# A change to a kernel

A Trainium2 kernel in raw Bass. Each change is traced through the code before it is run; then its result is given, and at the end why.

## The inputs

From the reference program:

~~~python
D_MODEL = 1024
BATCH = 1
SEQ = 512
DEPTH = 1
F32 = jnp.float32
EPS = 1e-6
MEM_LEN = 256
GRID_W = 64
CONV_W = 3
ML_HEADS = 4
ML_HEAD_DIM = 128
ML_WIDTH = ML_HEADS * ML_HEAD_DIM
ML_CHUNK = 64
NA_HEADS = 8
NA_HEAD_DIM = 64
NA_WIDTH = NA_HEADS * NA_HEAD_DIM
NA_WIN_ROWS_MAX = 8
NA_WIN_COLS = 16
XA_HEADS = 4
XA_HEAD_DIM = 128
XA_WIDTH = XA_HEADS * XA_HEAD_DIM
N_BRANCHES = 3
D_FF = 2816
IN_SPLITS = (ML_WIDTH, ML_WIDTH, ML_WIDTH, ML_WIDTH, 4 * ML_HEADS, 3 * NA_WIDTH, XA_WIDTH, N_BRANCHES * D_MODEL)
IN_WIDTH = sum(IN_SPLITS)
NEG_INIT = -1e30
DEPTH_2 = 2
N_A = DEPTH_2 // 2
N_B = DEPTH_2 - N_A
N_HEADS = 16
HEAD_DIM = D_MODEL // N_HEADS
Q_BLOCK = 128
_drawn_inputs = setup_inputs
def setup_inputs(seed=0):
    out = dict(first_inputs(seed))
    for name, value in second_inputs(seed + 1).items():
        if name != "x":
            out[name + "_2"] = value
    return out
def setup_inputs(seed=0):
    import zlib
    import numpy as np
    out = dict(_drawn_inputs(seed))
    spreads = {}
    factors = {'b_ml_igate': 8.0,
     'b_ml_conv': 7.156,
     'ml_norm_g': 2.826,
     'na_rpb': 5.397,
     'mem_norm_g': 8.0,
     'b_merge_gate': 8.0,
     'b_ffn_conv': 4.186,
     'attn_norm_2': 3.394,
     'ffn_norm_2': 5.395,
     'kv_norm_2': 28.728,
     'k_norm_2': 32.707,
     'q_norm_2': 27.253}
    for name, (base, spread) in spreads.items():
        noise = np.random.default_rng([zlib.crc32(name.encode()), seed]).standard_normal(out[name].shape)
        drawn = base * np.exp(spread * noise) if base else spread * noise
        out[name] = __import__('jax').numpy.asarray(drawn.astype(out[name].dtype))
    for name, factor in factors.items():
        out[name] = (out[name] * factor).astype(out[name].dtype)
    return out
~~~

## The kernel

This version passes the check below. Parts that the changes do not touch are left out, as marked.

~~~python
import numpy as np
import concourse.bass as bass
from concourse import mybir
F32 = mybir.dt.float32
F32R = mybir.dt.float32r
ALU = mybir.AluOpType
ACT = mybir.ActivationFunctionType
AX = mybir.AxisListType
P = 128
D = 1024
KB = D // P
S = 512
TB = S // P
M = 256
MB = M // P
F = 2816
FB = F // P
NSLOT = 4
UW = KB * P
EPS = 1e-6
NEG = -1e30
ML_H, XA_H, FA_PAIRS, NA_PAIRS = 4, 4, 8, 4
GRID = 64
RPB_R, RPB_C = 15, 31
RPB_W = GRID - 16 + RPB_C + GRID - 16
DOWN_KC = (8, 7, 7)
_COLS = [("mix_g", KB), ("mem_g", KB), ("mlc0", 8), ("mlc1", 8), ("mlc2", 8), ("mlb", 8), ("mlg", 4),
# ... lines 28 to 31 left out
COL, NCOL = {}, 0
# ... lines 33 to 35 left out
SLOTS = []
# ... lines 37 to 54 left out
UNITS = [u for u, _ in SLOTS if u is not None]
UIDX = {u: n for n, u in enumerate(UNITS)}
NATT = len(UNITS)
BIAS_AFTER = {("naq", 0): 0, ("naq", 1): 1, ("naq", 3): 2, ("mlq", 0): 3}
STEPS = [s for _, s in SLOTS if s is not None and s[0] in ("xa", "na")]
SIDX = {s: n for n, s in enumerate(STEPS)}
LEV = {}
VEV = {}
PRE, EXTRA = [], []
GATE_T = SLOTS.index((("gate", 0), ("xa", 0, 3)))
# ... lines 65 to 68 left out
    if _prev is not None and _prev[0] in ("memv", "nav", "mlv"):
# ... lines 70 to 80 left out
U, O = {}, {}
# ... lines 82 to 86 left out
UM, OM = U["merge"] - 6, O["merge"] - 6
FA_L = 7
# ... lines 89 to 92 left out
NUNITS = _u
HALF = ("mlq", "mlk", "mlo", "mg")
SPL = {"mem": 0, "x": 8, "out": 16, "down0": 24, "aout": 32, "down1": 40, "bout": 48}
NORM = {"mem": 0, "x": 1, "out": 2, "down0": 3, "aout": 4, "down1": 5, "bout": 6}
def two_blocks(nc, A, out):
    base = (nc.sbuf_base + 63) // 64 * 64
    top = [base]
    def fixed(name, shape, dt=F32):
        t = nc.alloc_sbuf_tensor_at(name, shape, dt, offset=top[0])
        n = 4
        for d in shape[1:]:
            n *= d
        top[0] += (n + 31) // 32 * 32
        return t
    X = fixed("X", [P, KB, S])
    XH = fixed("XH", [P, KB, S], F32R)
    XL = fixed("XL", [P, KB, S], F32R)
    RAW = fixed("RAW", [P, NSLOT, UW])
    WH = fixed("WH", [P, NSLOT, UW], F32R)
    WL = fixed("WL", [P, NSLOT, UW], F32R)
    R = fixed("R", [P, S])
    RM = fixed("RM", [P, M])
    SS = fixed("SS", [P, S])
    SQ = fixed("SQ", [P, S])
    TA = fixed("TA", [P, S])
    TC = fixed("TC", [P, S])
    TD = fixed("TD", [P, S])
    TE = fixed("TE", [P, S])
    ONES = fixed("ONES", [P, P])
    BLK = fixed("BLK", [P, P])
    IDN = fixed("IDN", [P, P])
    LO = fixed("LO", [P, P])
    UP = fixed("UP", [P, P])
    PAR = fixed("PAR", [P, NCOL])
    HB = fixed("HB", [P, 24])
    UT = fixed("UT", [P, TB, 64])
    EPSC = fixed("EPSC", [P, 2])
    GE = fixed("GE", [P, KB])
    MX = fixed("MX", [P, 2])
    NX = fixed("NX", [P, 2])
    RS = fixed("RS", [P, 2])
    RI = fixed("RI", [P, 2])
    zone = top[0]
    assert zone + 91 * 1024 <= nc.sbuf_usable_end, (zone, nc.sbuf_usable_end)
    def at(name, kib, shape, dt=F32):
        n = 4
        for d in shape[1:]:
            n *= d
        assert kib * 1024 + n <= 91 * 1024
        return nc.alloc_sbuf_tensor_at(name, shape, dt, offset=zone + int(kib * 1024))
    NM = at("NM", 90, [P, 2, P])
    Y = at("Y", 0, [P, 12, S])
    MEMT = at("MEMT", 0, [P, KB, M])
    SX = at("SX", 24, [P, 2, S])
    PT = at("PT", 28, [P, 2, S])
    PB = at("PB", 32, [P, 3, S])
    ZERO = at("ZERO", 32, [P, M])
    GU = at("GU", 34, [64, 2, S])
    Q = at("Q", 38, [P, 2, S])
    K = at("K", 42, [P, 2, S])
    V = at("V", 46, [P, 2, TB, P])
    SO = at("SO", 50, [P, 2, S])
    XQ = at("XQ", 38, [P, 4, S])
    MK = at("MK", 46, [P, 4, M])
    MV = at("MV", 50, [P, MB, 4 * P])
    GT = at("GT", 54, [64, 4, S])
    UE = at("UE", 54, [P, ML_H, 4, S])
    MH = at("MH", 62, [P, KB, M], F32R)
    ML = at("ML", 70, [P, KB, M], F32R)
    QN = at("QN", 62, [P, 2, S])
    KN = at("KN", 66, [P, 2, S])
    VN = at("VN", 70, [P, 2, TB, P])
    BN = at("BN", 74, [P, 2, 2, 14, GRID])
    FI = at("FI", 54, [P, 2, S])
    EG = at("EG", 76, [P, 6, S])
    YH = at("YH", 24, [P, 12, S], F32R)
    YL = at("YL", 48, [P, 12, S], F32R)
    GH = at("GH", 0, [P, KB, S], F32R)
    GL = at("GL", 72, [P, KB, S], F32R)
    FH = at("FH", 0, [P, FB, S], F32R)
    FL = at("FL", 44, [P, FB, S], F32R)
    AH = at("AH", 0, [P, KB, S], F32R)
    AL = at("AL", 16, [P, KB, S], F32R)
    FQ = at("FQ", 32, [P, 2, S])
    FK = at("FK", 36, [P, 2, S])
    FV = at("FV", 40, [P, 2, TB, P])
    FG = at("FG", 44, [P, 2, S])
    FX = at("FX", 48, [P, 2, S])
    FP = at("FP", 52, [P, 2, S])
    CB = at("CB", 56, [P, 2, 2, S])
    FY = at("FY", 64, [P, KB, S])
    FC = at("FC", 80, [16, 3, S])
    NMR = at("NMR", 86, [P, 2, P], F32R)
    IDR = at("IDR", 87, [P, P], F32R)
    UE_AT = (0, 3, 2, 1)
    bank = [nc.alloc_psum_tensor(f"bank{b}", [P, S], F32) for b in range(8)]
    LB = bank[0:2]
    SB = bank[2:4]
    TRB = bank[4:6]
    OB = bank[6:8]
    NB = bank[7]
    gates_d = nc.dram_tensor("gates_scratch", [2, 64, S], F32, kind="Internal").ap()
    fc_d = nc.dram_tensor("forget_scratch", [16, S], F32, kind="Internal").ap()
    sem = nc.alloc_semaphore
    raw_full = [sem(f"raw_full{s}") for s in range(NSLOT)]
    hi_ready, lo_ready, unit_done = sem("hi_ready"), sem("lo_ready"), sem("unit_done")
    lin_free = sem("lin_free")
    par_ready = sem("par_ready")
    x_in, par_in, mem_in, consts, masks = [sem(f"x_in{h}") for h in range(4)], sem("par_in"), sem("mem_in"), sem("consts"), sem("masks")
    sq_ready, split_ready = sem("sq_ready"), sem("split_ready")
    fin_sum = sem("fin_sum")
    norm_sum, r_ready = sem("norm_sum"), sem("r_ready")
    epi_done, half_act, v_src, v_ready = sem("epi_done"), sem("half_act"), sem("v_src"), sem("v_ready")
    extra_full = sem("extra_full")
    s_full, s_read, mx_ready, p_exp, p_ready = (sem(n) for n in ("s_full", "s_read", "mx_ready", "p_exp", "p_ready"))
    t_full, t_out, pv_done, o_free = sem("t_full"), sem("t_out"), sem("pv_done"), sem("o_free")
    bias_in = [sem("bias_in0"), sem("bias_in1")]
    bias_ready = sem("bias_ready")
    gate_dve, gate_act, gates_out, ue_in = sem("gate_dve"), sem("gate_act"), sem("gates_out"), sem("ue_in")
    e_arg, e_ready, ms_full, ms_read, mp_ready, mpv_done, nd_free = (
        sem(n) for n in ("e_arg", "e_ready", "ms_full", "ms_read", "mp_ready", "mpv_done", "nd_free"))
    h_ready, h_sq, h_sum, h_rs, y_arg, y_done = (sem(n) for n in ("h_ready", "h_sq", "h_sum", "h_rs", "y_arg", "y_done"))
    yh_ready, y_ready = sem("yh_ready"), sem("y_ready")
    mg_arg, mg_act, mrg, mrg_hi, mrg_lo = (sem(n) for n in ("mg_arg", "mg_act", "mrg", "mrg_hi", "mrg_lo"))
    conv_ready, glu_ready, ff_ready, ffh_ready, ffl_ready = (
        sem(n) for n in ("conv_ready", "glu_ready", "ff_ready", "ffh_ready", "ffl_ready"))
    a_ready, ah_ready, al_ready = sem("a_ready"), sem("ah_ready"), sem("al_ready")
    fgate_dve, fgate_act, fc_out = sem("fgate_dve"), sem("fgate_act"), sem("fc_out")
    cb_in = [sem("cb_in0"), sem("cb_in1")]
    q_raw, q_sq, q_sum, q_rs, fg_ready = (sem(n) for n in ("q_raw", "q_sq", "q_sum", "q_rs", "fg_ready"))
    f_src, f_trs, f_v, f_g, f_th, f_epi = (sem(n) for n in ("f_src", "f_trs", "f_v", "f_g", "f_th", "f_epi"))
    fs_full, fs_read, fmx, fp_exp, fp_ready, ft_full, ft_out, fpv, fo_free, fy = (
        sem(n) for n in ("fs_full", "fs_read", "fmx", "fp_exp", "fp_ready", "ft_full", "ft_out", "fpv", "fo_free",
                         "fy"))
    oh_ready, ol_ready = sem("oh_ready"), sem("ol_ready")
    out_done = sem("out_done")
    def col(name, n=0, rows=slice(0, P)):
        return PAR[rows, bass.ds(COL[name] + n, 1)]
    def blk(t, n):
        return t[:, bass.ds(n, 1), :].rearrange("p o s -> p (o s)")
    block = nc.Block()
    block.__enter__()
    @block.sync
    def _(sp):
        def load(u0, j, i, per, src, width):
            s = (u0 + j) % NSLOT
            if u0 + j >= NSLOT:
                sp.wait_ge(lo_ready, i * per + (u0 + j - NSLOT + 1))
            sp.dma_start(RAW[:, s, 0:width], src).then_inc(raw_full[s], 16)
        def stream(name, w, iters, per):
            with sp.Fori(0, iters) as i:
                for j in range(per):
                    load(U[name], j, i, per, w[bass.ds(i * per + j, 1), :, :].rearrange("o p n -> p (o n)"), UW)
        def stream_down(name, w):
            with sp.Fori(0, 2) as i:
                for j in range(12):
                    k0 = sum(DOWN_KC[:j % 3]) * P
                    kw = DOWN_KC[j % 3] * P
                    load(U[name], j, i, 12,
                         w[bass.ds(i * 4 + j // 3, 1), :, k0:k0 + kw].rearrange("o p n -> p (o n)"), kw)
        sp.dma_start(PAR[:], A["par"]).then_inc(par_in, 16)
        sp.dma_start(MEMT[:], A["mem"]).then_inc(mem_in, 16)
        for u in range(NATT):
            load(0, u, 0, 0, A["w_att"][u, :, :], UW)
            if u < 4:
                sp.dma_start(X[:, 2 * u:2 * u + 2, :], A["x"][:, 2 * u:2 * u + 2, :]).then_inc(x_in[u], 16)
            if UNITS[u] in BIAS_AFTER:
                p = BIAS_AFTER[UNITS[u]]
                if p == 0:
                    sp.wait_ge(unit_done, 8)
                if p >= 2:
                    sp.wait_ge(s_read, 2 * (SIDX[("na", p - 2, 3)] + 1))
                sp.dma_start(BN[:, p % 2, :, :, :], A["rpb"][p, :, :, :, :]).then_inc(bias_in[p % 2], 16)
            heads = {("mlq", 1): (0,), ("mlq", 2): (1, 2, 3)}.get(UNITS[u], ())
            if heads:
# ... lines 268 to 295 left out
        for p in range(FA_PAIRS + 1):
            for j in range(4):
                if p < FA_PAIRS:
                    load(U["fa"], 4 * p + j, 0, 0, A["w_fa"][4 * p + j, :, :], UW)
                if p >= 1 and j == 1:
                    pp = p - 1
# ... lines 302 to 311 left out
        for n in range(KB):
            sp.wait_ge(lin_free, O["down2"] + n + 3)
            sp.dma_start(out[n, :, :], X[:, n, :]).then_inc(out_done, 16)
        sp.wait_ge(out_done, 16 * KB)
    @block.gpsimd
    def _(pool):
        def lo(u0, j, i, per):
            s = (u0 + j) % NSLOT
            pool.wait_ge(hi_ready, i * per + (u0 + j + 1))
            nc.gpsimd.tensor_tensor(WL[:, s, :], RAW[:, s, :], WH[:, s, :].bitcast(F32), ALU.subtract)\
                .then_inc(lo_ready, 1)
        def los(name, iters, per):
            with pool.Fori(0, iters) as i:
                for j in range(per):
                    lo(U[name], j, i, per)
        for t, v in ((ONES, 1.0), (BLK, 0.0), (IDN, 0.0), (LO, 1.0), (UP, 1.0), (NM, 0.0), (EPSC, EPS), (ZERO, 0.0)):
            nc.gpsimd.memset(t[:], v).then_inc(consts, 1)
        pool.wait_ge(consts, 8)
# ... lines 330 to 382 left out
    def _(act):
        A_ = nc.scalar.activation
        def hi(u0, j, i, per):
            if not isinstance(i, int) or u0 + j + i * per < NUNITS:
                s = (u0 + j) % NSLOT
                act.wait_ge(raw_full[s], i * (16 * per // NSLOT) + 16 * ((u0 + j) // NSLOT + 1))
                if u0 + j >= NSLOT:
                    act.wait_ge(unit_done, i * per + (u0 + j - NSLOT + 1))
                A_(WH[:, s, :], RAW[:, s, :], ACT.Copy).then_inc(hi_ready, 1)
        AHEAD = 3
        LN_EXP = "natural_log_exp_and_others"
        def split(src, n, name, g, dst, width=S):
            c = SPL[name] + n
            if c >= 2:
                act.wait_ge(split_ready, c - 1)
            A_((SQ, TE)[c % 2][:, 0:width], src, ACT.Square)
            A_(dst, src, ACT.Identity, scale=g).then_inc(sq_ready, 1)
        def rstd(name, dst, width, inv):
            if name != "down0":
                act.preload_act_table_set(LN_EXP)
            act.wait_ge(norm_sum, NORM[name] + 1)
            A_(TE[:, 0:width], NB[:, 0:width], ACT.Ln, scale=inv, bias=EPSC[:, 0:1])
            act.drain()
            A_(dst, TE[:, 0:width], ACT.Exp, scale=-0.5).then_inc(r_ready, 1)
        act.preload_act_table_set(LN_EXP)
        act.wait_ge(par_in, 16)
# ... lines 409 to 411 left out
        def x_split(n):
            if n % 2 == 0:
                act.wait_ge(x_in[n // 2], 16)
            split(X[:, n, :], n, "x", col("mix_g", n), XH[:, n, :])
# ... lines 416 to 422 left out
        for t, (un, st) in enumerate(SLOTS):
# ... lines 424 to 442 left out
            if st and st[0] == "ml":
# ... lines 444 to 446 left out
                A_(SX[:, 0, P * s:S], SX[:, 0, P * s:S], ACT.Exp, scale=-1.0)
                A_(SX[:, 1, 0:P * (s + 1)], SX[:, 1, 0:P * (s + 1)], ACT.Exp, scale=-1.0).then_inc(e_ready, 1)
            if st and st[0] in ("ml", "end") and st[1] >= 1:
                h = st[1] - 1
# ... lines 451 to 453 left out
                if st[2] == 3:
# ... lines 455 to 457 left out
                    act.drain()
                    A_(TD[:], TD[:], ACT.Exp, scale=-0.5).then_inc(h_rs, 1)
            if un and un[0] in HALF:
                k = sum(1 for x in UNITS[:u] if x[0] in HALF)
                act.wait_ge(half_act, k + 1)
                if un[0] == "mlo":
                    A_(SO[:, un[1] % 2, :], TA[:], ACT.Tanh, scale=0.5).then_inc(y_arg, 1)
                elif un[0] == "mg":
                    q = un[1]
                    A_(EG[:, q, :], TA[:], ACT.Tanh, scale=0.5, bias=HB[:, q % 3 * 8 + q // 3:q % 3 * 8 + q // 3 + 1])\
                        .then_inc(y_arg, 1)
                else:
                    A_(TA[:], TC[:], ACT.Tanh, scale=0.5).then_inc(y_arg, 1)
            if t == GATE_T + 1:
                act.wait_ge(gate_dve, 1)
# ... lines 473 to 475 left out
                act.drain()
                A_(GT[:, 2, :], GT[:, 2, :], ACT.Ln, bias=ONES[0:64, 0:1]).then_inc(gate_act, 1)
            if t == GATE_T + 4:
                act.wait_ge(gate_dve, 2)
                A_(GU[:, 1, :], GU[:, 1, :], ACT.Exp, scale=-1.0).then_inc(gate_act, 1)
                act.wait_ge(gate_act, 2)
                act.dma_start(gates_d[0, :, :], GU[:, 0, :]).then_inc(gates_out, 16)
# ... lines 483 to 496 left out
        def merged_hi(i, n):
            act.wait_ge(mrg, i * 2 + (n + 1))
            A_(blk(GH, i * 2 + n), TA[:], ACT.Copy).then_inc(mrg_hi, 1)
# ... lines 500 to 503 left out
        with act.Fori(1, 4) as i:
            for n in range(2):
                for b in range(3):
                    hi(UM, 6 * n + b + AHEAD, i, 12)
                    act.wait_ge(mg_arg, i * 6 + (3 * n + b - 5))
                    A_(TC[:] if b == 0 else TD[:] if b == 1 else TE[:], TA[:], ACT.Tanh, scale=0.5,
                       bias=HB[:, bass.ds(i * 2 + (b * 8 + n), 1)]).then_inc(mg_act, 1)
                for b in range(3):
                    hi(UM, 6 * n + 3 + b + AHEAD, i, 12)
                merged_hi(i, n)
        def residual(name, iters, per, outs, gain, last=False, between=None):
            def body(i, at_end):
                for j in range(per):
                    if not (at_end and j + AHEAD >= per):
                        hi(U[name], j + AHEAD, i, per)
                    if (j + 1) % (per // outs) == 0:
                        n = j // (per // outs)
                        nn = i * outs + n
                        if not last:
                            act.wait_ge(lin_free, i * outs + (O[name] + n + 3))
                            act.wait_ge(split_ready, i * outs + (SPL[name] + n))
                            A_(blk(XH, nn), blk(X, nn), ACT.Identity, scale=col(gain, nn))
                            if name == "down0":
                                A_(TE[:], blk(X, nn), ACT.Square, scale=GE[:, bass.ds(nn, 1)])
                            A_(SQ[:], blk(X, nn), ACT.Square).then_inc(sq_ready, 1)
            if last:
                body(0, False)
                body(1, True)
            else:
# ... lines 533 to 535 left out
                if name == "down0":
                    act.preload_act_table_set(LN_EXP)
                    act.wait_ge(fin_sum, 1)
                    A_(TD[:], bank[6][:], ACT.Ln, scale=1.0 / D, bias=EPSC[:, 1:2])
                    act.wait_ge(norm_sum, NORM[name] + 1)
                    act.drain()
                    A_(SS[:], TD[:], ACT.Exp, scale=-0.5)
                if between:
                    between()
                rstd(name, R[:], S, 1.0 / D)
        def up(name, l, iters, fn):
            with act.Fori(0, iters) as i:
                for n in range(2):
                    hi(U[name], 2 * n + AHEAD, i, 4)
                    act.wait_ge(conv_ready, i * 2 + (FB * l + n + 1))
                    A_(TD[:], TC[:], fn).then_inc(glu_ready, 1)
                    hi(U[name], 2 * n + 1 + AHEAD, i, 4)
                    act.wait_ge(ff_ready, i * 2 + (FB * l + n + 1))
                    A_(blk(FH, i * 2 + n), TA[:], ACT.Copy).then_inc(ffh_ready, 1)
        residual("out", 2, 4, 4, "fg0")
        up("up0", 0, 11, ACT.Gelu_apprx_tanh)
        residual("down0", 2, 12, 4, "ag0")
        with act.Fori(0, 2) as i:
            for n in range(4):
                for r in range(3):
                    hi(U["ain"], 3 * n + r + AHEAD, i, 12)
                act.wait_ge(a_ready, i * 4 + (n + 1))
                A_(blk(AH, i * 4 + n), TA[:], ACT.Copy).then_inc(ah_ready, 1)
        residual("aout", 2, 4, 4, "fg1")
        up("up1", 1, 11, ACT.Silu)
        def other_split():
            act.wait_ge(unit_done, U["f"])
            with act.Fori(0, KB) as i:
                A_(blk(AH, i), blk(X, i), ACT.Identity, scale=col("ag1", i)).then_inc(ah_ready, 1)
        residual("down1", 2, 12, 4, "kvg", between=other_split)
        hi(U["f"], AHEAD, 0, 0)
        A_(NMR[:], NM[:], ACT.Copy)
        A_(IDR[:], IDN[:], ACT.Copy)
        act.drain()
        def o_split(n):
            act.wait_ge(fy, n + 1)
            if n == 0:
                act.wait_ge(unit_done, U["bout"])
            A_(AH[:, n, :], FY[:, n, :], ACT.Copy).then_inc(oh_ready, 1)
        for p in range(FA_PAIRS + 1):
            for s in range(4):
                if p < FA_PAIRS:
                    hi(U["fa"], 4 * p + s + AHEAD, 0, 0)
                if p >= 1:
                    g = 4 * (p - 1) + s
                    nk = P * (s + 1)
                    for j in range(2):
                        act.wait_ge(fmx, 2 * g + j + 1)
                        A_(FX[:, j, 0:nk], FX[:, j, 0:nk], ACT.Exp, bias=NX[:, j:j + 1],
                           accum_out=RS[:, j:j + 1]).then_inc(fp_exp, 1)
                if p < FA_PAIRS and s in (1, 2):
                    act.wait_ge(q_sum, 2 * p + s)
                    A_(TD[:], LB[(O["fa"] + FA_L * p + (1, 3)[s - 1]) % 2][:], ACT.Ln, scale=1.0 / 64,
                       bias=EPSC[:, 0:1])
                    act.drain()
                    A_(TD[:], TD[:], ACT.Exp, scale=-0.5).then_inc(q_rs, 1)
                if p < FA_PAIRS and s < 2:
                    act.wait_ge(q_raw, 2 * p + s + 1)
                    A_(SQ[:], TA[:], ACT.Square).then_inc(q_sq, 1)
                if p == 0 and s == 0:
                    act.wait_ge(fgate_dve, 1)
                    A_(FC[:, 2, :], FC[:, 2, :], ACT.Abs)
                    act.drain()
                    A_(FC[:, 2, :], FC[:, 2, :], ACT.Exp, scale=-1.0)
                    act.drain()
                    A_(FC[:, 2, :], FC[:, 2, :], ACT.Ln, bias=ONES[0:16, 0:1]).then_inc(fgate_act, 1)
                if p == 0 and s == 2:
                    act.wait_ge(fgate_dve, 2)
                    act.dma_start(fc_d[:, :], FC[:, 1, :]).then_inc(fc_out, 16)
                if p < FA_PAIRS and s == 3:
                    act.wait_ge(f_g, p + 1)
                    A_(TE[:], TC[:], ACT.Exp, scale=-1.0).then_inc(f_th, 1)
                    act.drain()
                    A_(TE[:], TE[:], ACT.Ln, bias=ONES[:, 0:1])
                    act.drain()
                    A_(FG[:, p % 2, :], TE[:], ACT.Exp, scale=-1.0).then_inc(fg_ready, 1)
                if p >= 1:
                    for j in range(2):
                        act.wait_ge(ft_full, 2 * g + j + 1)
                        if g >= 1:
                            act.wait_ge(fpv, 2 * g + j - 1)
                        A_(FP[:, j, 0:nk], TRB[j][:, 0:nk], ACT.Copy).then_inc(ft_out, 1)
                if p == FA_PAIRS and s >= 1:
                    o_split(2 * s - 2)
                    o_split(2 * s - 1)
        for n in (6, 7):
            o_split(n)
        residual("bout", 2, 4, 4, "fg2")
        up("up2", 2, 11, ACT.Silu)
        residual("down2", 2, 12, 4, None, last=True)
    @block.vector
    def _(dve):
        v = nc.vector
        def split(src, n, name, g, h, l, width=S, acc=SS):
            c = SPL[name] + n
            dve.wait_ge(sq_ready, c + 1)
            v.tensor_tensor(acc[:, 0:width], acc[:, 0:width], (SQ, TE)[c % 2][:, 0:width], ALU.add)
            v.scalar_tensor_tensor(out=l, in0=src, scalar=g, in1=h.bitcast(F32), op0=ALU.mult,
                                   op1=ALU.subtract).then_inc(split_ready, 1)
        dve.sem_inc(lin_free, 2)
        v.memset(SS[:], 0.0)
        v.memset(TD[:, 0:M], 0.0)
        dve.wait_ge(par_in, 16)
        v.tensor_scalar(HB[:], PAR[:, COL["bmg"]:COL["bmg"] + 24], 0.5, None, ALU.mult)
# ... lines 645 to 649 left out
        v.tensor_tensor(GE[:], fin, fin, ALU.mult)
        v.tensor_scalar(PAR[:, COL["qn"]:COL["qn"] + 1], PAR[:, COL["qn"]:COL["qn"] + 1], 0.125, None, ALU.mult)
        dve.drain().then_inc(par_ready, 1)
        for n in range(KB):
            split(MEMT[:, n, :], n, "mem", col("mem_g", n), MH[:, n, :], ML[:, n, :], M, TD)
            dve.drain()
        def x_split(n):
            split(X[:, n, :], n, "x", col("mix_g", n), XH[:, n, :], XL[:, n, :])
            dve.drain()
        def read_lin(ev, out_, in1, scalar=None):
            b = LB[LEV[ev] % 2]
            if scalar is None:
                v.tensor_tensor(out_, b[:, 0:in1.shape[1]], in1, ALU.mult).then_inc(lin_free, 1)
            else:
                v.scalar_tensor_tensor(out=out_, in0=b[:, 0:in1.shape[1]], scalar=scalar, in1=in1, op0=ALU.mult,
                                       op1=ALU.mult).then_inc(lin_free, 1)
        def conv3(c, taps, n, bias, off):
            mid = 0 - off
            w = [col(x, n) for x in taps]
            if bias is not None:
                v.tensor_scalar(TC[:], c[:], w[mid], col(bias, n), ALU.mult, ALU.add)
            else:
                v.tensor_scalar(TC[:], c[:], w[mid], None, ALU.mult)
            last = None
            for k in range(3):
# ... lines 675 to 678 left out
                if d < 0:
                    last = v.scalar_tensor_tensor(out=TC[:, -d:S], in0=c[:, 0:S + d], scalar=w[k],
                                                  in1=TC[:, -d:S], op0=ALU.mult, op1=ALU.add)
                else:
                    last = v.scalar_tensor_tensor(out=TC[:, 0:S - d], in0=c[:, d:S], scalar=w[k],
                                                  in1=TC[:, 0:S - d], op0=ALU.mult, op1=ALU.add)
            return last
        halfs = 0
        extras = 0
        MC = 0.25 * 128 ** -0.5
        for t, (un, st) in enumerate(SLOTS):
# ... lines 690 to 702 left out
            if st and st[0] in ("xa", "na"):
# ... lines 704 to 707 left out
                for j in range(2):
# ... lines 709 to 715 left out
                    v.tensor_tensor_reduce(out=SX[:, j, 0:nk], in0=SB[j][:, 0:nk], in1=b, scale=1.0, scalar=NEG,
                                           op0=ALU.add, op1=ALU.max, accum_out=MX[:, j:j + 1]).then_inc(s_read, 1)
                    dve.drain()
                    v.tensor_scalar(NX[:, j:j + 1], MX[:, j:j + 1], -1.0, None, ALU.mult).then_inc(mx_ready, 1)
# ... lines 720 to 752 left out
            if st and st[0] in ("ml", "end") and st[1] >= 1:
                h, s = st[1] - 1, st[2]
                if s == 0:
# ... lines 756 to 763 left out
                    v.tensor_copy(TE[:], bank[4][:])
                    v.tensor_copy(SS[:], bank[6][:]).then_inc(nd_free, 1)
                if s == 1:
                    dve.drain()
                    v.reciprocal(FI[:, 0, :], FI[:, 0, :])
                if s == 2:
# ... lines 770 to 773 left out
                    dve.drain()
                    v.tensor_tensor(FI[:, 0, :], FI[:, 0, :], FI[:, 1, :], ALU.add).then_inc(h_ready, 1)
            for e in PRE[t]:
                extras += 1
                dve.wait_ge(extra_full, extras)
                v.tensor_copy(TD[:], LB[LEV[e] % 2][:]).then_inc(lin_free, 1)
                dve.drain().then_inc(h_sum, 1)
                v.scalar_tensor_tensor(out=FI[:, 0, :], in0=SO[:, e[1] % 2, :], scalar=1.0, in1=FI[:, 0, :],
# ... lines 782 to 835 left out
            if t == GATE_T + 3:
# ... lines 837 to 841 left out
                dve.drain()
                v.tensor_tensor(GU[:, 1, :], GT[:, 2, :], GU[:, 0, :], ALU.add).then_inc(gate_dve, 1)
                dve.drain().then_inc(v_src, 1)
            for e in EXTRA[t]:
# ... lines 846 to 855 left out
                else:
                    d, w = UT[:], 4 * 64
                v.tensor_copy(d, b[:, 0:w].rearrange("p (t c) -> p t c", c=d.shape[2])).then_inc(lin_free, 1)
                dve.drain().then_inc(v_ready, 1)
            if PRE[t]:
# ... lines 861 to 866 left out
        for n in range(12):
            dve.wait_ge(yh_ready, n + 1)
            v.tensor_tensor(YL[:, n, :], Y[:, n, :], YH[:, n, :].bitcast(F32), ALU.subtract).then_inc(mrg_lo, 1)
        def merge_block(i, n, gates, u0, o0, j0):
            for b in range(3):
                g = gates[b]
                dve.wait_ge(unit_done, i * 12 + (u0 + j0 + b + 1))
                v.scalar_tensor_tensor(out=g, in0=g, scalar=1.0, in1=LB[(o0 + j0 + b) % 2][:],
                                       op0=ALU.add, op1=ALU.mult).then_inc(lin_free, 1)
                dve.drain()
                if b == 1:
# ... lines 878 to 887 left out
        with dve.Fori(1, 4) as i:
            for n in range(2):
                for b in range(3):
                    j = 6 * n + b
                    dve.wait_ge(unit_done, i * 12 + (UM + j + 1))
                    v.tensor_tensor(TA[:], LB[(OM + j) % 2][:], R[:], ALU.mult).then_inc(lin_free, 1)
                    dve.drain().then_inc(mg_arg, 1)
                    dve.wait_ge(mg_act, i * 6 + (3 * n + b - 5))
                merge_block(i, n, (TC[:], TD[:], TE[:]), UM, OM, 6 * n + 3)
        def residual(name, iters, per, outs, gain, last=False, between=None):
# ... lines 898 to 901 left out
            with dve.Fori(0, iters) as i:
                for n in range(outs):
                    nn = i * outs + n
                    dve.wait_ge(unit_done, i * per + (U[name] + (n + 1) * per // outs))
                    v.tensor_tensor(blk(X, nn), blk(X, nn), LB[(O[name] + n) % 2][:], ALU.add).then_inc(lin_free, 1)
                    if not last:
                        dve.drain()
                        dve.wait_ge(sq_ready, i * outs + (SPL[name] + n + 1))
                        v.tensor_tensor(SS[:], SS[:], SQ[:], ALU.add)
                        if name == "down0":
                            v.tensor_tensor(TC[:], TC[:], TE[:], ALU.add)
                        v.scalar_tensor_tensor(out=blk(XL, nn), in0=blk(X, nn), scalar=col(gain, nn),
                                               in1=blk(XH, nn).bitcast(F32), op0=ALU.mult, op1=ALU.subtract)\
                            .then_inc(split_ready, 1)
            if between:
                between()
            if not last:
                dve.wait_ge(r_ready, NORM[name] + 1)
        def up(name, l, iters, off, taps, bias):
            with dve.Fori(0, iters) as i:
                for n in range(2):
                    nn = i * 2 + n
                    dve.wait_ge(unit_done, i * 4 + (U[name] + 2 * n + 1))
                    v.tensor_tensor(TA[:], LB[0 if (O[name] % 2) == 0 else 1][:], R[:], ALU.mult)\
                        .then_inc(lin_free, 1)
                    dve.drain()
                    conv3(TA, taps, nn, bias, off).then_inc(conv_ready, 1)
                    dve.wait_ge(unit_done, i * 4 + (U[name] + 2 * n + 2))
                    v.tensor_tensor(TE[:], LB[1 if (O[name] % 2) == 0 else 0][:], R[:], ALU.mult)\
                        .then_inc(lin_free, 1)
                    dve.drain()
                    dve.wait_ge(glu_ready, i * 2 + (FB * l + n + 1))
                    v.tensor_tensor(TA[:], TE[:], TD[:], ALU.mult).then_inc(ff_ready, 1)
                    dve.wait_ge(ffh_ready, i * 2 + (FB * l + n + 1))
                    v.tensor_tensor(blk(FL, nn), TA[:], blk(FH, nn).bitcast(F32), ALU.subtract).then_inc(ffl_ready, 1)
# ... lines 937 to 940 left out
        with dve.Fori(0, 2) as i:
            for n in range(4):
                for r, dst in enumerate((TE, TD, TA)):
                    j = 3 * n + r
                    dve.wait_ge(unit_done, i * 12 + (U["ain"] + j + 1))
                    v.tensor_tensor(dst[:], LB[(O["ain"] + j) % 2][:], SS[:], ALU.mult).then_inc(lin_free, 1)
                v.scalar_tensor_tensor(out=blk(X, i * 4 + n), in0=blk(X, i * 4 + n), scalar=col("fin", i * 4 + n),
                                       in1=R[:], op0=ALU.mult, op1=ALU.mult)
                dve.drain()
                v.tensor_tensor(TA[:], TA[:], TD[:], ALU.mult)
                dve.drain()
                conv3(TA, ("ac0", "ac1", "ac2"), i * 4 + n, None, -2)
# ... lines 953 to 960 left out
        def other_split():
            with dve.Fori(0, KB) as i:
                dve.wait_ge(ah_ready, i + (KB + 1))
                v.scalar_tensor_tensor(out=blk(AL, i), in0=blk(X, i), scalar=col("ag1", i),
                                       in1=blk(AH, i).bitcast(F32), op0=ALU.mult, op1=ALU.subtract)\
                    .then_inc(al_ready, 1)
        residual("down1", 2, 12, 4, "kvg", between=other_split)
        dve.wait_ge(unit_done, U["f"] + 1)
        v.tensor_tensor(TA[0:16, :], LB[O["f"] % 2][0:16, :], R[0:16, :], ALU.mult).then_inc(lin_free, 1)
        dve.drain()
        v.tensor_scalar(TA[0:16, :], TA[0:16, :], col("bf", 0, slice(0, 16)), None, ALU.add)
        dve.drain()
        v.tensor_scalar(FC[:, 0, :], TA[0:16, :], 0.0, None, ALU.min)
        v.tensor_copy(FC[:, 2, :], TA[0:16, :]).then_inc(fgate_dve, 1)
        v.memset(TE[0:16, :], 1.0)
        dve.drain()
        def o_split(n):
            dve.wait_ge(oh_ready, n + 1)
            v.tensor_tensor(AL[:, n, :], FY[:, n, :], AH[:, n, :].bitcast(F32), ALU.subtract).then_inc(ol_ready, 1)
        def o_gate(pp):
            dve.wait_ge(fpv, 8 * (pp + 1))
            dve.wait_ge(fg_ready, pp + 1)
            v.tensor_tensor(FY[:, pp, :], OB[0][:], FG[:, pp % 2, :], ALU.mult).then_inc(fo_free, 1)
            dve.drain().then_inc(fy, 1)
        for p in range(FA_PAIRS + 1):
            o0 = O["fa"] + FA_L * p
            for s in range(4):
                if p >= 1:
                    pp = p - 1
                    g = 4 * pp + s
                    nk = P * (s + 1)
                    if s == 0:
                        dve.wait_ge(cb_in[pp % 2], 32 * (pp // 2 + 1))
                    for j in range(2):
                        dve.wait_ge(fs_full, 2 * g + j + 1)
                        if g >= 1:
                            dve.wait_ge(ft_full, 2 * g + j - 1)
                        v.tensor_tensor_reduce(out=FX[:, j, 0:nk], in0=SB[j][:, 0:nk], in1=CB[:, pp % 2, j, 0:nk],
                                               scale=1.0, scalar=NEG, op0=ALU.add, op1=ALU.max,
                                               accum_out=MX[:, j:j + 1]).then_inc(fs_read, 1)
                        dve.drain()
                        v.tensor_scalar(NX[:, j:j + 1], MX[:, j:j + 1], -1.0, None, ALU.mult).then_inc(fmx, 1)
                    for j in range(2):
                        dve.wait_ge(fp_exp, 2 * g + j + 1)
                        v.reciprocal(RI[:, j:j + 1], RS[:, j:j + 1])
                        dve.drain()
                        v.tensor_scalar(FX[:, j, 0:nk], FX[:, j, 0:nk], RI[:, j:j + 1], None, ALU.mult)\
                            .then_inc(fp_ready, 1)
                if p < FA_PAIRS:
                    if s in (1, 2):
                        dve.wait_ge(q_rs, 2 * p + s)
                        v.scalar_tensor_tensor(out=(FK if s == 1 else FQ)[:, p % 2, :], in0=TA[:],
                                               scalar=col("kn" if s == 1 else "qn"), in1=TD[:], op0=ALU.mult,
                                               op1=ALU.mult).then_inc(f_epi, 1)
                        dve.sem_inc(lin_free, 1)
                        dve.drain()
                    if s == 3:
                        dve.wait_ge(f_trs, p + 1)
                        v.tensor_copy(FV[:, p % 2, :, :], LB[(o0 + 5) % 2][:].rearrange("p (t c) -> p t c", c=P))\
                            .then_inc(lin_free, 1)
                        dve.drain().then_inc(f_v, 1)
                    dve.wait_ge(unit_done, U["fa"] + 4 * p + s + 1)
                    b = LB[(o0 + (0, 2, 4, 6)[s]) % 2]
                    if s < 2:
                        v.tensor_tensor(TA[:], b[:], R[:], ALU.mult).then_inc(lin_free, 1)
                        dve.drain().then_inc(q_raw, 1)
                        if p == 0 and s == 1:
                            dve.wait_ge(fgate_act, 1)
                            v.tensor_tensor(FC[:, 0, :], FC[:, 2, :], FC[:, 0, :], ALU.subtract)
                            dve.drain()
                            v.tensor_tensor_scan(FC[:, 1, :], TE[0:16, :], FC[:, 0, :], 0.0, ALU.mult, ALU.add)\
                                .then_inc(fgate_dve, 1)
                    elif s == 2:
                        if p:
                            dve.wait_ge(f_th, p)
                        v.tensor_tensor(TC[:], b[:], R[:], ALU.mult).then_inc(lin_free, 1)
                        dve.drain().then_inc(f_src, 1)
                    else:
                        v.tensor_tensor(TC[:], b[:], R[:], ALU.mult).then_inc(lin_free, 1)
                        dve.drain()
                        v.tensor_scalar(TC[:], TC[:], -87.0, None, ALU.max)
                        dve.drain().then_inc(f_g, 1)
                if p >= 2 and s == 0:
                    o_gate(p - 2)
                if p == FA_PAIRS and s >= 1:
                    o_split(2 * s - 2)
                    o_split(2 * s - 1)
        o_split(6)
        o_gate(7)
        o_split(7)
        residual("bout", 2, 4, 4, "fg2")
        up("up2", 2, 11, -2, ("fc20", "fc21", "fc22"), None)
        residual("down2", 2, 12, 4, None, last=True)
    @block.tensor
    def _(pe):
        mm = nc.tensor.matmul
        def unit(u0, j, i, per, kc, xh, xl, k0, dst, start=True, stop=True, width=S, ready=None, before_last=None):
            s = (u0 + j) % NSLOT
            pe.wait_ge(lo_ready, i * per + (u0 + j + 1))
            for k in range(kc):
                if before_last and k == kc - 1:
# ... lines 1062 to 1070 left out
        def norm(name, src, width, total):
            pe.wait_ge(split_ready, total)
            if NORM[name]:
                pe.wait_ge(r_ready, NORM[name])
            if name == "down0":
                mm(bank[6][:], ONES[:], TC[:], start=True, stop=True).then_inc(fin_sum, 1)
            mm(NB[:, 0:width], ONES[:], src, start=True, stop=True).then_inc(norm_sum, 1)
        pe.wait_ge(consts, 8)
        pe.wait_ge(masks, 1)
        def need(un):
            pe.wait_ge(epi_done, UIDX[un] + 1)
# ... lines 1082 to 1119 left out
        for t, (un, st) in enumerate(SLOTS):
# ... lines 1121 to 1152 left out
            for e in PRE[t]:
                pe.wait_ge(lin_free, LEV[e] + 1)
                pe.wait_ge(h_sq, e[1] + 1)
                mm(LB[LEV[e] % 2][:], ONES[:], SQ[:], start=True, stop=True).then_inc(extra_full, 1)
            if un:
                o = LEV[un]
                pe.wait_ge(lin_free, o + 1)
                if un[0] in ("memk", "memv"):
                    unit(0, UIDX[un], 0, 0, KB, MH, ML, 0, LB[o % 2], width=M,
# ... lines 1162 to 1169 left out
            for e in EXTRA[t]:
                o = LEV[e]
                pe.wait_ge(lin_free, o + 1)
                if e[1] == "gate":
                    pe.wait_ge(v_src, VEV[e[1:]] + 1)
# ... lines 1175 to 1183 left out
            if st and st[0] in ("xa", "na"):
                for j in range(2):
# ... lines 1186 to 1190 left out
                    last.then_inc(t_full, 1)
        def branch(u0, o0, j, i, b):
            pe.wait_ge(lin_free, i * 12 + (o0 + j + 1))
            unit(u0, j, i, 12, 4, YH, YL, (4, 0, 8)[b], LB[(o0 + j) % 2])
        pe.wait_ge(mrg_lo, 12)
        for j in range(6):
            branch(U["merge"], O["merge"], j, 0, j % 3)
        with pe.Fori(1, 4) as i:
            for j in range(12):
                if j % 6 < 3:
                    pe.wait_ge(lin_free, i * 12 + (OM + j + 1))
                    unit(UM, j, i, 12, KB, XH, XL, 0, LB[(OM + j) % 2])
                else:
                    branch(UM, OM, j, i, j % 6 - 3)
        def linear(name, iters, per, xh, xl, ready, norm_of=None, before_last=None):
            def body(i, first):
                for j in range(per):
                    pe.wait_ge(lin_free, i * per + (O[name] + j + 1))
                    if first and j == 0:
                        unit(U[name], j, i, per, KB, xh, xl, 0, LB[O[name] % 2], ready=ready,
                             before_last=before_last)
                        if norm_of:
                            norm(norm_of, SS[:], S, SPL[norm_of] + KB)
                    else:
                        unit(U[name], j, i, per, KB, xh, xl, 0, LB[(O[name] + j) % 2])
# ... lines 1216 to 1218 left out
        def down(name, l):
            with pe.Fori(0, 2) as i:
                for j in range(12):
                    if j % 3 == 0:
                        pe.wait_ge(lin_free, i * 4 + (O[name] + j // 3 + 1))
                    k0 = sum(DOWN_KC[:j % 3])
                    unit(U[name], j, i, 12, DOWN_KC[j % 3], FH, FL, k0, LB[(O[name] + j // 3) % 2],
                         start=j % 3 == 0, stop=j % 3 == 2, ready=(ffl_ready, FB * l + k0) if j < 3 else None)
        def after(name):
            return (split_ready, SPL[name])
# ... lines 1229 to 1234 left out
        down("down1", 1)
        pe.wait_ge(lin_free, O["f"] + 1)
        unit(U["f"], 0, 0, 0, KB, XH, XL, 0, LB[O["f"] % 2], ready=after("down1"))
        norm("down1", SS[:], S, SPL["down1"] + KB)
        def f_products(pp, s):
            g = 4 * pp + s
            for j in range(2):
                pe.wait_ge(ft_out, 2 * g + j + 1)
                if s == 0 and j == 0:
                    pe.wait_ge(f_v, pp + 1)
                    if pp:
                        pe.wait_ge(fo_free, pp)
                for k in range(s + 1):
                    last = mm(OB[0][64 * j:64 * j + 64, P * s:P * (s + 1)], FV[:, pp % 2, k, 64 * j:64 * j + 64],
                              FP[:, j, k * P:(k + 1) * P], start=k == 0, stop=k == s)
                last.then_inc(fpv, 1)
        for p in range(FA_PAIRS + 1):
            o0 = O["fa"] + FA_L * p
            for s in range(4):
                if p >= 1:
# ... lines 1255 to 1257 left out
                    if s == 0:
                        pe.wait_ge(f_epi, 2 * p)
                    for j in range(2):
                        if g >= 1:
# ... lines 1262 to 1269 left out
                if p < FA_PAIRS:
                    o = o0 + (0, 1, 3, 5)[s]
                    pe.wait_ge(lin_free, o + 1)
                    if s in (1, 2):
                        pe.wait_ge(q_sq, 2 * p + s)
                        mm(LB[o % 2][:], BLK[:], SQ[:], start=True, stop=True).then_inc(q_sum, 1)
                    if s == 3:
                        pe.wait_ge(f_src, p + 1)
# ... lines 1278 to 1281 left out
                    if s >= 1:
                        o += 1
                        pe.wait_ge(lin_free, o + 1)
                    xh, xl = ((XH, XL), (AH, AL), (XH, XL), (AH, AL))[s]
                    unit(U["fa"], 4 * p + s, 0, 0, KB, xh, xl, 0, LB[o % 2],
# ... lines 1287 to 1304 left out
def _units(w):
    k, n = w.shape
    return np.ascontiguousarray(w.reshape(k // P, P, n // P, P).transpose(2, 1, 0, 3).reshape(n // P, P, k))
def _cols(v):
    return np.asarray(v).reshape(-1, P).T
def kernel(**inp):
# ... lines 1311 to 1333 left out
    def pairs(w, parts):
        u = _units(w)
        n = len(u) // parts
        return np.ascontiguousarray(u.reshape(parts, n, P, -1).transpose(1, 0, 2, 3).reshape(parts * n, P, -1))
# ... lines 1338 to 1352 left out
    par = {"mix_g": g["mix_norm_g"][0], "mem_g": g["mem_norm_g"][0], "mlb": g["b_ml_conv"][0],
# ... lines 1354 to 1356 left out
           "kn": np.tile(g["k_norm_2"], 2), "qn": np.tile(g["q_norm_2"][0], 2)}
# ... lines 1358 to 1376 left out
    aps = {k: nc.dram_tensor("in_" + k, a.shape, F32, kind="ExternalInput").ap() for k, a in arrays.items()}
    out = nc.dram_tensor("out_x", (KB, P, S), F32, kind="ExternalOutput").ap()
# ... lines 1379 to 1382 left out
~~~

## The check

Each version is built for the chip and then run in the instruction-level simulator with its race detector on. The run must end, and the outputs must be finite and agree with the reference within bounds. A version can fail by a data race, a semaphore race, a deadlock, NaN or inf, wrong values, a read of memory that it has not written, or a refusal by the build. The simulator fills memory that was never written with NaN and refuses most reads of bytes that still belong to an earlier tile. The race detector takes semaphore waits and drains, with what follows from them, as order. Queue order serves between TensorE's matmuls and transposes, except in the row-tile case below; on another engine it does not order a compute instruction's write after an earlier compute instruction's read, whatever the distance. It also counts as data races, when nothing orders them, two engines on one PSUM bank and 32-partition quadrant, reads included; two matmuls from different row tiles of one tiling mode into one bank and quadrant; and two Pool instructions in which different Q7 cores both read or both write the same 16 partitions, the cores being counted from each operand's start partition. A wait on an engine's compute instruction covers its earlier compute instructions. Most reads of SBUF or PSUM bytes last written under another tensor's name are refused, padding included.

## Change 1, to the kernel above

~~~diff
--- before.py
+++ after.py
@@ -219,7 +219,8 @@
     a_ready, ah_ready, al_ready = sem("a_ready"), sem("ah_ready"), sem("al_ready")
     fgate_dve, fgate_act, fc_out = sem("fgate_dve"), sem("fgate_act"), sem("fc_out")
     cb_in = [sem("cb_in0"), sem("cb_in1")]
-    q_raw, q_sq, q_sum, q_rs, fg_ready = (sem(n) for n in ("q_raw", "q_sq", "q_sum", "q_rs", "fg_ready"))
+    q_raw, q_sq, q_sum, q_ms, q_rs, fg_ready = (
+        sem(n) for n in ("q_raw", "q_sq", "q_sum", "q_ms", "q_rs", "fg_ready"))
     f_src, f_trs, f_v, f_g, f_th, f_epi = (sem(n) for n in ("f_src", "f_trs", "f_v", "f_g", "f_th", "f_epi"))
     fs_full, fs_read, fmx, fp_exp, fp_ready, ft_full, ft_out, fpv, fo_free, fy = (
         sem(n) for n in ("fs_full", "fs_read", "fmx", "fp_exp", "fp_ready", "ft_full", "ft_out", "fpv", "fo_free",
@@ -589,9 +590,8 @@
                         A_(FX[:, j, 0:nk], FX[:, j, 0:nk], ACT.Exp, bias=NX[:, j:j + 1],
                            accum_out=RS[:, j:j + 1]).then_inc(fp_exp, 1)
                 if p < FA_PAIRS and s in (1, 2):
-                    act.wait_ge(q_sum, 2 * p + s)
-                    A_(TD[:], LB[(O["fa"] + FA_L * p + (1, 3)[s - 1]) % 2][:], ACT.Ln, scale=1.0 / 64,
-                       bias=EPSC[:, 0:1])
+                    act.wait_ge(q_ms, 2 * p + s)
+                    A_(TD[:], SS[:], ACT.Ln)
                     act.drain()
                     A_(TD[:], TD[:], ACT.Exp, scale=-0.5).then_inc(q_rs, 1)
                 if p < FA_PAIRS and s < 2:
@@ -1008,11 +1008,21 @@
                             .then_inc(fp_ready, 1)
                 if p < FA_PAIRS:
                     if s in (1, 2):
+                        dve.wait_ge(q_sum, 2 * p + s)
+                        v.tensor_scalar(SS[:], LB[(o0 + (1, 3)[s - 1]) % 2][:], 1.0 / 64, EPSC[:, 0:1], ALU.mult,
+                                        ALU.add).then_inc(lin_free, 1)
+                        dve.drain().then_inc(q_ms, 1)
                         dve.wait_ge(q_rs, 2 * p + s)
-                        v.scalar_tensor_tensor(out=(FK if s == 1 else FQ)[:, p % 2, :], in0=TA[:],
-                                               scalar=col("kn" if s == 1 else "qn"), in1=TD[:], op0=ALU.mult,
-                                               op1=ALU.mult).then_inc(f_epi, 1)
-                        dve.sem_inc(lin_free, 1)
+                        v.tensor_tensor(SS[:], SS[:], TD[:], ALU.mult)
+                        v.scalar_tensor_tensor(out=TA[:], in0=TA[:], scalar=col("kn" if s == 1 else "qn"),
+                                               in1=TD[:], op0=ALU.mult, op1=ALU.mult)
+                        dve.drain()
+                        v.tensor_tensor(SS[:], SS[:], TD[:], ALU.mult)
+                        dve.drain()
+                        v.tensor_scalar(SS[:], SS[:], -0.5, 1.5, ALU.mult, ALU.add)
+                        dve.drain()
+                        v.tensor_tensor((FK if s == 1 else FQ)[:, p % 2, :], TA[:], SS[:], ALU.mult)\
+                            .then_inc(f_epi, 1)
                         dve.drain()
                     if s == 3:
                         dve.wait_ge(f_trs, p + 1)
~~~

### Trace

1. The diff, hunk by hunk.
- Hunk 1: one more semaphore, `q_ms`.
- Hunk 2, ScalarE, s in (1, 2): waits on `q_ms` in place of `q_sum`; the `Ln` reads `SS` (SBUF) in place of an `LB` bank, without scale or bias. The `drain` and the `Exp` with `q_rs` stay.
- Hunk 3, VectorE, s in (1, 2): new wait on `q_sum`; a `tensor_scalar` from `LB` into `SS` that carries `lin_free`; a drain that carries `q_ms`; then a Newton step on `SS`, `TA`, `TD`; the write of `FK`/`FQ` carries `f_epi`. `dve.sem_inc(lin_free, 1)` is removed.

2. Semaphore counts. PE increments `q_sum` once for each (p, s) with s in (1, 2). The values are 1, 2 for p=0; 7, 8 for p=3; 15, 16 for p=7. These equal 2p+s, the value that VectorE now waits for. `q_ms` gets one increment per such step from one engine, and ScalarE waits for 2p+s: also 1, 2 … 15, 16. `q_rs` and `f_epi` keep one increment per step. One semaphore is added against the 256 on the core, of which some are reserved (the Trainium skill, "Trainium Architecture — The Big Picture"); the printed list is near one hundred.

3. `lin_free`. One increment is removed and one added per step, so seven per p remain: s=0 one, s=1 two, s=2 two, s=3 two, matching `FA_L = 7`. The increment now comes with the VectorE read of the bank. Does an earlier release let PE overwrite a bank that someone still reads? The initial `dve.sem_inc(lin_free, 2)` means `pe.wait_ge(lin_free, o + 1)` needs output o−2 released. Output o0+1 (the sum) is released by the `tensor_scalar`, now its only reader, since ScalarE no longer touches the bank. Output o0+3 reuses that bank only after the release. Order of increments on VectorE is still o0, o0+1, o0+2, and so on.

4. Bank index and collision. PE writes `LB[o % 2]` with `o = o0 + (0, 1, 3, 5)[s]`: o0+1 for s=1, o0+3 for s=2. VectorE reads `LB[(o0 + (1, 3)[s - 1]) % 2]`, the same bank, after `q_sum`. Meanwhile PE writes unit o0+2 (or o0+4) into the other bank of `LB`. ScalarE reads `TRB` (banks 4, 5) in this phase. Each bank has one engine at a time. The operand has one PSUM tensor input and an fp32 pointer scalar `EPSC[:, 0:1]` in SBUF, written by the Pool `memset` at the start and ordered through PE's `pe.wait_ge(consts, 8)` and then `q_sum`.

5. Deadlock? ScalarE at (p, s): `fp_exp` block, wait `q_ms`, Ln/Exp, then wait `q_raw`. VectorE at (p, s): softmax block (needs `fp_exp`, issued earlier on ScalarE in the same step), wait `q_sum`, increment `q_ms`, wait `q_rs`. `q_sum` at s=1 needs `q_sq` ≥ 2p+1, from ScalarE's step s=0, which needs `q_raw` from VectorE's step s=0. At s=2 it needs `q_sq` ≥ 2p+2 from ScalarE's step s=1, which comes after the Ln/Exp of s=1 and needs `q_raw` from VectorE's s=1. Formerly VectorE waited on `q_rs`, which already implied `q_sum`, so the PE dependency is not new. ScalarE now also waits for VectorE's softmax block of the same step; that block needs `fs_full`, `ft_full` of the previous step and `fp_exp`, none of which depends on ScalarE's later lines in that step. No cycle forms. Part of PE's loop (lines 1255–1257, 1262–1269, 1278–1281, 1287–1304) is left out.

6. Is `SS` free? Its previous readers are `norm("down1", SS[:], …)` on PE and VectorE's own accumulation. VectorE passes `dve.wait_ge(r_ready, NORM[name] + 1)`, which follows `norm_sum` from that matmul, so the first write at p=0, s=1 is ordered. After the loop, `residual("bout")` accumulates into `SS`. Its head (lines 898–901) is left out. At entry to "aout", `SS` holds ScalarE's `Exp` result from "down0" and at entry to "down1" it holds the previous sum, so a reset is required by the passing code; the lines themselves are unseen and carry no weight in the verdict.

7. Cross-engine use of `SS` and `TD`. VectorE writes `SS`, drains with `q_ms`; ScalarE reads `SS` in `Ln`, drains, runs `Exp` with `q_rs`; VectorE overwrites `SS` after `dve.wait_ge(q_rs, 2 * p + s)`, which covers the `Ln`. ScalarE's next write of `TD` waits on the next `q_ms`, which comes from a VectorE drain after all reads of `TD` in the previous step. On ScalarE, the `Ln` of s=2 writes `TD` after the `Exp` of s=1; the chain `q_rs`, VectorE, `q_ms` orders them. Both buffers are covered.

8. Neighbours on VectorE. The Trainium skill, "VectorE: DVE Perf Modes", warns that a same-engine read after write needs real ordering.
- `tensor_scalar` into `SS`: earlier accesses of `SS` end at the final `dve.drain()` of the previous step.
- First `tensor_tensor(SS, SS, TD)` follows the `q_ms` drain.
- The `scalar_tensor_tensor` on `TA` follows it with no drain. One touches `SS`, the other `TA`; both only read `TD`. No hazard lies between them.
- A drain stands before the second `SS*TD`, before the affine step, and before the final product that reads `TA` and `SS`.
- The last `dve.drain()` precedes `v.tensor_tensor(TA[:], b[:], R[:], …)` at s=1.
All inputs start at partition 0.

9. The new in-place write of `TA`. Could ScalarE's `A_(SQ[:], TA[:], ACT.Square).then_inc(q_sq, 1)` still be reading? At (p, s) the content of `TA` came from step s−1, squared with `q_sq` = 2p+s. PE waits `q_sq` ≥ 2p+s before the matmul that increments `q_sum`, and VectorE waits on `q_sum` at that value before the write. The chain closes it. The VectorE write of `TA` in step s−1 ends in `dve.drain().then_inc(q_raw, 1)`.

10. `FK`/`FQ`. The write sits at the same place in the step, behind the same waits plus new ones, and `f_epi` rides on the writing instruction. PE's `pe.wait_ge(f_epi, 2 * p)` still covers both writes of pair p−1.

11. Values. m = sum/64 + 1e-6, the same argument as the old fused scale and bias; `EPSC` column 0 is the column used before. r = exp(−0.5·ln m). Then `SS` = m·r, m·r·r, and 1.5 − 0.5·m·r², which is near 1. `TA` = TA·g·r, and the output is TA·g·r·(1.5 − 0.5·m·r²): one Newton step for the inverse root. m > 0, so `Ln` is finite; m·r = √m cannot overflow. The large factors on `k_norm_2` and `q_norm_2` enter once, as before.

12. Weighing. Counts agree, banks are released by their reader, no wait cycle appears, and the arithmetic only refines r. The riskiest new access is the in-place write of `TA` against ScalarE's `Square`, closed by `dve.wait_ge(q_sum, 2 * p + s)` through `pe.wait_ge(q_sq, 2 * p + s)`. The remaining doubt is the dirty `SS` entering `residual("bout")`, whose head is left out. The printed lines show no fault, so a pass is forecast.

Verdict before the run: it passes the check (chance of passing: 85 in 100).

### Result

The version passed the check.

## Why change 1 passed

A near version failed with a data race:

~~~text
PsumBankConflict: PSUM bank conflict (core 0): Activation READ(bank0) and the earlier DVE READ(bank0) both use PSUM bank 0, partitions 0-31, and nothing orders them: the earlier instruction is DVE instruction #1142 and engine Activation is only synchronized with DVE instructions through #1141.
[cut]
~~~

From that version to this one:

~~~diff
--- before.py
+++ after.py
@@ -220,5 +220,6 @@
     fgate_dve, fgate_act, fc_out = sem("fgate_dve"), sem("fgate_act"), sem("fc_out")
     cb_in = [sem("cb_in0"), sem("cb_in1")]
-    q_raw, q_sq, q_sum, q_rs, fg_ready = (sem(n) for n in ("q_raw", "q_sq", "q_sum", "q_rs", "fg_ready"))
+    q_raw, q_sq, q_sum, q_ms, q_rs, fg_ready = (
+        sem(n) for n in ("q_raw", "q_sq", "q_sum", "q_ms", "q_rs", "fg_ready"))
     f_src, f_trs, f_v, f_g, f_th, f_epi = (sem(n) for n in ("f_src", "f_trs", "f_v", "f_g", "f_th", "f_epi"))
     fs_full, fs_read, fmx, fp_exp, fp_ready, ft_full, ft_out, fpv, fo_free, fy = (
@@ -590,7 +591,6 @@
                            accum_out=RS[:, j:j + 1]).then_inc(fp_exp, 1)
                 if p < FA_PAIRS and s in (1, 2):
-                    act.wait_ge(q_sum, 2 * p + s)
-                    A_(TD[:], LB[(O["fa"] + FA_L * p + (1, 3)[s - 1]) % 2][:], ACT.Ln, scale=1.0 / 64,
-                       bias=EPSC[:, 0:1])
+                    act.wait_ge(q_ms, 2 * p + s)
+                    A_(TD[:], SS[:], ACT.Ln)
                     act.drain()
                     A_(TD[:], TD[:], ACT.Exp, scale=-0.5).then_inc(q_rs, 1)
@@ -1011,8 +1011,7 @@
                         dve.wait_ge(q_sum, 2 * p + s)
                         v.tensor_scalar(SS[:], LB[(o0 + (1, 3)[s - 1]) % 2][:], 1.0 / 64, EPSC[:, 0:1], ALU.mult,
-                                        ALU.add)
-                        dve.drain()
+                                        ALU.add).then_inc(lin_free, 1)
+                        dve.drain().then_inc(q_ms, 1)
                         dve.wait_ge(q_rs, 2 * p + s)
-                        dve.sem_inc(lin_free, 1)
                         v.tensor_tensor(SS[:], SS[:], TD[:], ALU.mult)
                         v.scalar_tensor_tensor(out=TA[:], in0=TA[:], scalar=col("kn" if s == 1 else "qn"),
~~~

The Newton step needs m = sum/64 + EPS on VectorE, and both versions get it by a VectorE read of the `LB` bank that holds the `BLK` sum. In the original kernel ScalarE's `Ln` was the only reader of that bank, behind `q_sum`.

The near version kept that `Ln` on `LB[(O["fa"] + FA_L * p + (1, 3)[s - 1]) % 2]` and added the VectorE `tensor_scalar` on the same bank. Both waited only on `q_sum` at 2p+s, so nothing ordered them against each other. The message names an Activation READ(bank0) and DVE READ(bank0) #1142, with Activation synchronized only through #1141. `LB = bank[0:2]` contains bank 0. The `Ln` is the only printed ScalarE read of `LB`, and the diff removes it; the `tensor_scalar` is the VectorE read of that bank that the passing original did not have.

The rule comes from the message and from the Trainium skill, "PSUM — Partial Sum Buffer": two engines on one bank and quadrant collide even when both read, and colliding readers mostly get wrong data.

This version leaves one reader. ScalarE runs `A_(TD[:], SS[:], ACT.Ln)` on SBUF after `act.wait_ge(q_ms, 2 * p + s)`, met by `dve.drain().then_inc(q_ms, 1)`. The release `.then_inc(lin_free, 1)` rides on the single PSUM read, so PE rewrites the bank only after it. The simulator pass settles nothing about the chip (not run).

The trace in hindsight. Steps 3 and 4 decided it: the `tensor_scalar` is the sum bank's only reader and carries its release. The counts hold: 2p+s gives 1, 2 up to 15, 16, and `lin_free` gets 1+2+2+2 = 7 per pair. Step 12 ranked the in-place `TA` write as riskiest; the near run shows the shared read of the sum bank was the sharper place. Step 5 rested partly on left-out PE lines and step 6 on the unseen head of `residual`. The pass settles both for the simulator: no wait cycle, and the Newton values left in `SS` do not spoil `residual("bout")`.

To carry over. When a change makes a second engine need a matmul result in PSUM, check that only one engine reads that bank and quadrant at a time: a shared wait on the producer's semaphore does not order the two readers. Check also that the bank's release follows its last reader.
